# A change to a kernel

A Trainium2 kernel in Tile. Each change is traced through the code before it is run; then its result is given, and at the end why.

## The inputs

From the reference program:

~~~python
D_MODEL = 1024
BATCH = 1
SEQ = 256
DEPTH = 2
N_MIXERS = 2
N_ATTN_LAYERS = (DEPTH + 1) // 2
N_SSD_LAYERS = DEPTH // 2
MEM_LEN = 256
EPS = 1e-6
DA_HEAD_DIM = 64
DA_N_HEADS = D_MODEL // (2 * DA_HEAD_DIM)
DA_QK_WIDTH = DA_N_HEADS * 2 * DA_HEAD_DIM
DA_V_WIDTH = DA_N_HEADS * 2 * DA_HEAD_DIM
DA_IN_WIDTH = 2 * DA_QK_WIDTH + DA_V_WIDTH
Q_BLOCK = 128
ROPE_THETA = 10000.0
SSD_EXPAND = 2
SSD_D_INNER = SSD_EXPAND * D_MODEL
SSD_HEAD_DIM = 64
SSD_N_HEADS = SSD_D_INNER // SSD_HEAD_DIM
SSD_N_GROUPS = 8
SSD_HEADS_PER_GROUP = SSD_N_HEADS // SSD_N_GROUPS
SSD_D_STATE = 128
SSD_CONV_WIDTH = 4
SSD_CONV_DIM = SSD_D_INNER + 2 * SSD_N_GROUPS * SSD_D_STATE
SSD_IN_WIDTH = SSD_D_INNER + SSD_CONV_DIM + SSD_N_HEADS
SSD_CHUNK = 128
XA_N_HEADS = 4
XA_HEAD_DIM = D_MODEL // XA_N_HEADS
FFN_HIDDEN = 2816
kernel_name = "hybrid_diffattn_mamba2_macaron_memxattn"
~~~

## The kernel

This version passes the check below. Parts that the changes do not touch are left out, as marked.

~~~python
from contextlib import ExitStack
import concourse.bass as bass
import concourse.tile as tile
from concourse import mybir
from concourse._compat import with_exitstack
F32 = mybir.dt.float32
F32R = mybir.dt.float32r
BF16 = mybir.dt.bfloat16
I32 = mybir.dt.int32
AF = mybir.ActivationFunctionType
ALU = mybir.AluOpType
AX = mybir.AxisListType
P = 128
S = 256
# ... lines 15 to 18 left out
EPS = 1e-6
AHEAD = 2
T = dict(gate=5.5, hid=3.0, turn=1.3, row=5.0, rot=5.5, probs=(1.0, 4.0, 7.0, 10.0), tp=8.5, heads=4.5, otp=6.5,
         xprobs=5.0, xtp=5.5, xo=3.0, evac=1.5)
TWO_PI = 6.283185307179586
C_ID, C_TRIU, C_MASK, C_INV, C_W = 0, 128, 256, 384, 416
# ... lines 25 to 30 left out
def _pieces(step):
# ... lines 32 to 36 left out
    for _ in range(3):
        c = Fraction(_b12(float(t)))
        out.append(float(c / Fraction(step)))
# ... lines 40 to 42 left out
def trunk(ctx, tc, a, out):
    nc = tc.nc
    const = ctx.enter_context(tc.tile_pool(name="const", bufs=1))
# ... lines 46 to 50 left out
    sm = ctx.enter_context(tc.tile_pool(name="sm", bufs=3))
# ... lines 52 to 59 left out
    def work(name, n=512, dt=F32):
        return wk.tile([P, n], dt, name=name, tag="v" if n <= 256 else "w")
    ident = const.tile([P, P], F32, name="ident")
    nc.scalar.dma_start(ident, a["cst"][:, C_ID:C_ID + P])
    rows0 = const.tile([KT + 1, P], F32, name="rows0")
    nc.scalar.dma_start(rows0, a["rows0"])
    h = [[const.tile([P, 512], F32, name=f"h{t}{c}") for c in range(2)] for t in range(2)]
# ... lines 67 to 72 left out
    cst = const.tile([P, C_W - P], F32, name="cst")
    triu = cst[:, C_TRIU - P:C_TRIU]
    neghalf = const.tile([P, 16], F32, name="neghalf")
    nc.gpsimd.memset(neghalf, -0.5)
    class Pipe:
# ... lines 78 to 80 left out
        def after(self, us, f):
            self.q.append((self.t + us, f))
# ... lines 83 to 89 left out
        def when(self, us, cond, f):
            self.after(us, lambda: f() if cond() else self.when(0.6, cond, f))
# ... lines 92 to 100 left out
    pipe = Pipe()
    units = []
    written = []
    class W:
        def __init__(self, src, k0, nk, c0, n):
            self.src, self.k0, self.nk, self.c0, self.n = src, k0, nk, c0, n
            self.t = None
        def load(self, k=None, nk=None):
# ... lines 109 to 116 left out
            nc.sync.dma_start(self.t[:, k:k + nk, :], self.src[r0:r0 + nk * P, self.c0:self.c0 + self.n]
                              .rearrange("(k p) c -> p k c", p=P))
    class Gran:
        def __init__(self, k0, nk, *parts, eng=None):
            self.k0, self.nk, self.parts, self.eng = k0, nk, parts, eng or nc.vector
            self.hi = None
        def split(self):
# ... lines 124 to 130 left out
            for w, c0, n in self.parts:
                w.load()
                src = w.t[:, self.k0 - w.k0:self.k0 - w.k0 + self.nk, c0:c0 + n]
                hv = self.hi[:, :, o:o + n]
                nc.scalar.copy(hv, src)
                self.eng.tensor_tensor(self.lo[:, :, o:o + n], src, hv.bitcast(F32), op=ALU.subtract)
# ... lines 137 to 143 left out
    def use(gr):
        for g in gr:
            ready(g.at + AHEAD + 1)
            yield g
    def run_units():
        for gs, _ in units:
            for g in gs:
                g.at = len(grans)
                grans.append(g)
# ... lines 153 to 168 left out
    def proj(kind, src, c0, ncol, norm, name, fins, eng=None):
        nk = 2048 // ncol
        ws = [W(src, k, nk, c0, ncol) for k in range(0, KT, nk)]
        for i, fin in enumerate(fins):
            def run(*gr, fin=fin):
                ps = v2(acc(name))
                for g in use(gr):
                    for k in range(g.nk):
                        kt = g.k0 + k
                        xh, xl = pipe.need(norm.x, kt)
                        for j in range(2):
                            js = slice(j * P, (j + 1) * P)
                            flags = (kt == 0 and j == 0, kt == KT - 1 and j == 1)
                            if kind == "a":
                                mm3(ps[:, j, :], g.hi[:, k, js], g.lo[:, k, js], xh, xl, *flags)
                            else:
                                mm3(ps[:, j, :], xh[:, js], xl[:, js], g.hi[:, k, :], g.lo[:, k, :], *flags)
                        pipe.pe(0.72)
                fin(ps)
            units.append(([Gran(k, 4, (ws[k // nk], 256 * i, 256), eng=eng if k and not i else None) for k in (0, 4)], run))
    def wide(parts, norm, name, fin, eng=None, single=False):
        ws = [[W(src, k, 4, c0, n) for k in range(0, KT, 4)] for src, c0, n in parts]
        def run(*gr):
            ps = [acc(name) for _ in range(2)]
            for g in use(gr):
                for k in range(g.nk):
                    kt = g.k0 + k
                    xh, xl = pipe.need(norm.x, kt)
                    if single and kt < 4:
                        for i, (l, r) in enumerate(((xh, g.hi), (xl, g.hi), (xh, g.lo))):
                            for t in range(2):
                                nc.tensor.matmul(ps[t], lhsT=l[:, t * P:(t + 1) * P], rhs=r[:, k, :],
                                                 start=kt == 0 and i == 0, stop=False)
                        pipe.pe(1.36)
                        continue
                    for t in range(2):
                        ts = slice(t * P, (t + 1) * P)
                        mm3(ps[t], xh[:, ts], xl[:, ts], g.hi[:, k, :], g.lo[:, k, :], kt == 0, kt == KT - 1)
                        pipe.pe(0.68)
            fin(ps)
        cut = [(k, 1) for k in range(KT)] if single else ((0, 2), (2, 2), (4, 2), (6, 2))
        units.append(([Gran(k, nk, *((w[k // 4], 0, n) for w, (_, _, n) in zip(ws, parts)),
                            eng=eng if k in ((3, 5) if single else (6,)) else None) for k, nk in cut], run))
    def out_b(src, nkt, lhs, fin, both=False):
        banks = [[], []]
        def run(*gr, half):
            if not banks[half]:
                banks[half] += [acc("out") for _ in range(2)]
            for g in use(gr):
                for k in range(g.nk):
                    kt = g.k0 + k
                    for t in range(2):
                        xh, xl = pipe.need(lhs, kt)
                        ts = slice(t * P, (t + 1) * P)
                        mm3(banks[half][t], xh[:, ts], xl[:, ts], g.hi[:, k, :], g.lo[:, k, :], kt == 0, kt == nkt - 1)
                        pipe.pe(0.68)
                    if kt == nkt - 1:
                        fin(half, banks[half])
        ks = range(0, nkt, 4)
        for half, k0 in ([(c, k) for k in ks for c in range(2)] if both else [(c, k) for c in range(2) for k in ks]):
            nk = min(4, nkt - k0)
            w = W(src, k0, nk, half * 512, 512)
            for k in range(k0, k0 + nk, 2):
                units.append(([Gran(k, 2, (w, 0, 512))], lambda *gr, half=half: run(*gr, half=half)))
    def split_act(dst_hi, dst_lo, src, scale):
        if not isinstance(src, (list, tuple)):
            dst_hi, dst_lo, src, scale = [dst_hi], [dst_lo], [src], [scale]
        for h_, s_, c_ in zip(dst_hi, src, scale):
# ... lines 237 to 245 stand in the diff
    class Norm:
        def __init__(self, gcol, first=False):
            self.g = gcol
            self.first = first
            self.src = h
            self.x = []
            self.ss = sm.tile([P, 16], F32, name="nss", tag="nss")
            self.n = 0
        def square(self, c):
            for t in range(2):
                junk = work("sq")
                nc.scalar.activation(junk, h[t][c], AF.Square, accum_out=self.ss[:, 2 * c + t:2 * c + t + 1])
            self.n += 1
            if self.n == 2:
                s = sm.tile([P, 16], F32, name="nsum", tag="nsum")
                nc.vector.tensor_tensor(s[:, 0:2], self.ss[:, 0:2], self.ss[:, 2:4], op=ALU.add)
                self.col = rpow(s[:, 0:2], 1.0 / D, 2, "rcol")
                if self.first:
                    pipe.after(1.5, self.scaled)
        def scaled(self):
            self.src = [[slot("hn") for _ in range(2)] for _ in range(2)]
            for c in range(2):
                for t in range(2):
                    nc.scalar.activation(self.src[t][c], h[t][c], AF.Copy, scale=self.col[:, t:t + 1])
                pipe.after(1.5 + 1.5 * c, lambda c=c: self.turn(c))
        def flip(self, c, i):
            ps = v2(small_ps("xt"))
            for j in range(2):
                f = (2 * i + j) * P
                for t in range(2):
                    nc.tensor.transpose(ps[:, j, t * P:(t + 1) * P], self.src[t][c][:, f:f + P], ident)
            return ps
        def put(self, k, *pss):
            x = [tuple(xp.tile([P, S], F32R, name=n, tag=n) for n in ("xh", "xl")) for _ in pss]
            split_act([xh for xh, _ in x], [xl for _, xl in x], pss, [self.g[:, k + j:k + j + 1] for j in range(len(pss))])
            self.x += x
        def turn(self, c):
            for i in range(2):
                ps = self.flip(c, i)
                self.put(4 * c + 2 * i, ps[:, 0, :], ps[:, 1, :])
        def add(self, c):
            def go():
# ... lines 288 to 291 left out
    def v2(t, j=2):
        return t.rearrange("p (j t) -> p j t", j=j)
    def upd(scale, norm):
        def fin(c, ps):
            for t in range(2):
                if scale == 1.0:
                    nc.vector.tensor_tensor(h[t][c], ps[t], h[t][c], op=ALU.add)
                else:
                    nc.vector.scalar_tensor_tensor(h[t][c], ps[t], scale, h[t][c], op0=ALU.mult, op1=ALU.add)
            norm.add(c)
        return fin
    cols0 = const.tile([P, KT + 1], F32, name="cols0")
    def begin(norm):
        nc.scalar.activation(lam, neghalf[:, 0:4], AF.Silu)
# ... lines 306 to 319 left out
        for i in range(2):
            ps = norm.flip(0, i)
            for j in range(2):
                k = 2 * i + j
                norm.put(k, ps[:, j, :])
# ... lines 325 to 327 left out
        def second():
            a = [norm.flip(1, i) for i in range(2)]
            for k in (4, 5, 6, 7):
                norm.put(k, a[k // 2 - 2][:, k % 2, :])
# ... lines 332 to 334 left out
        pipe.after(9.5, lambda: [norm.square(c) for c in range(2)])
        pipe.after(8.0, load_params)
    first_norm = nrm = Norm(cols0)
    pos_i = const.tile([P, 2], I32, name="pos")
    rows12 = slot("rows12")[:, :2 * P].rearrange("p (i c) -> p i c", i=2)
    rowpos = {nm: r for nm, r, _ in _rows()}
    vec = const.tile([P, 96], F32, name="vec")
    dtb, alog, dsk = vec[:, 0:32], vec[:, 32:64], vec[:, 64:96]
# ... lines 343 to 346 left out
    memt = [const.tile([P, S], F32, name=f"mem{j}") for j in range(KT)]
    mcol = const.tile([P, 16], F32, name="mcol")
    mnat = [[None, None], [None, None]]
    cols1 = const.tile([P, P], F32, name="cols1")
    cols2 = const.tile([P, P], F32, name="cols2")
    cossin = const.tile([P, 4, 32], F32, name="cossin")
    cos, sin = cossin[:, 0:2, :], cossin[:, 2:4, :]
    lam = const.tile([P, 4], F32, name="lam")
    mask_bf = const.tile([P, 3 * P], BF16, name="mask_bf")
    id_bf = const.tile([P, P], BF16, name="id_bf")
# ... lines 357 to 365 left out
    def param_cols():
        for src, dst in ((rows12[:, 0, :], cols1), (rows12[:, 1, :], cols2)):
            ps = small_ps("pcol")
            nc.tensor.transpose(ps[:, :P], src, ident)
            nc.vector.tensor_copy(dst, ps[:, :P])
# ... lines 371 to 381 left out
    def mem_prep():
        mss = sm.tile([P, 16], F32, name="mss", tag="mss", bufs=1)
        for t in range(2):
            for c in range(2):
                junk = work("junkm", 512)
                nc.scalar.activation(junk, mnat[t][c], AF.Square, accum_out=mss[:, 2 * c + t:2 * c + t + 1])
        nc.vector.tensor_tensor(mss[:, 4:6], mss[:, 0:2], mss[:, 2:4], op=ALU.add)
        nc.vector.tensor_scalar(mcol[:, 2:4], mss[:, 4:6], 1.0 / D, EPS, op0=ALU.mult, op1=ALU.add)
        nc.gpsimd.tensor_tensor(mcol[:, 0:2], mcol[:, 2:4], neghalf[:, 0:2], op=ALU.pow)
        for t in range(2):
            for c in range(2):
                nc.scalar.activation(mnat[t][c], mnat[t][c], AF.Copy, scale=mcol[:, t:t + 1])
        def turn(j):
# ... lines 395 to 397 left out
            nc.scalar.copy(memt[j], ps[:, :S])
        for j in range(KT):
            pipe.after(6.0 + 1.0 * j, lambda j=j: turn(j))
    def lam_col():
        pr = work("lampr", 128).rearrange("p (c d) -> p c d", c=2)
        l4 = lqk.rearrange("p (c t) d -> p c t d", t=2)
        tc.keep_in_program_order(nc.vector.tensor_tensor(pr, l4[:, :, 0, :], l4[:, :, 1, :], op=ALU.mult))
        nc.vector.tensor_reduce(lam[:, 0:2], pr, axis=AX.X, op=ALU.add)
# ... lines 406 to 409 left out
    def rope_tables():
        def work(name, n):
            return sm.tile([P, 64], F32, name=name, tag=name, bufs=2)
        ang = work("ang", S)
# ... lines 414 to 419 left out
        tot = work("tot", S)
        rest = ang
        first = True
        for step in (2.0 ** 19, 2.0 ** 7, 2.0 ** -5):
            big = 1.5 * 2.0 ** 23 * step
            part = work("part", S)
            v.tensor_scalar(part, rest, big, big, op0=ALU.add, op1=ALU.subtract)
            nr = work("nrest", S)
# ... lines 428 to 430 left out
            f = work("frac", S)
            k = work("whole", S)
            v.tensor_scalar(f, part, c1, None, op0=ALU.mult)
            v.tensor_scalar(k, f, 12582912.0, 12582912.0, op0=ALU.add, op1=ALU.subtract)
            v.tensor_tensor(f, f, k, op=ALU.subtract)
            v.scalar_tensor_tensor(f, part, c2, f, op0=ALU.mult, op1=ALU.add)
            if first:
                v.scalar_tensor_tensor(tot, part, c3, f, op0=ALU.mult, op1=ALU.add)
                first = False
            else:
                v.scalar_tensor_tensor(f, part, c3, f, op0=ALU.mult, op1=ALU.add)
                v.tensor_tensor(tot, tot, f, op=ALU.add)
        v.scalar_tensor_tensor(tot, rest, 1.0 / TWO_PI, tot, op0=ALU.mult, op1=ALU.add)
        k = work("whole2", S)
        v.tensor_scalar(k, tot, 12582912.0, 12582912.0, op0=ALU.add, op1=ALU.subtract)
        v.tensor_tensor(tot, tot, k, op=ALU.subtract)
        neg = work("neg", S)
        v.scalar_tensor_tensor(neg, tot, -1.0, tot, op0=ALU.mult, op1=ALU.max)
        v.tensor_scalar(neg, neg, -1.0, 0.25, op0=ALU.mult, op1=ALU.add)
        v.tensor_scalar(tot, tot, TWO_PI, 3.1415925, op0=ALU.mult, op1=ALU.min)
        v.tensor_scalar(tot, tot, -3.1415925, None, op0=ALU.max)
        nc.scalar.activation(cos.rearrange("p t f -> p (t f)"), neg, AF.Sin, scale=TWO_PI)
        nc.scalar.activation(sin.rearrange("p t f -> p (t f)"), tot, AF.Sin)
    def ffn_hidden(nm, l, norm, extra=None):
        hid = []
        box = {}
        def gated(c, ps, n):
            def run():
                box[c] = [work("gs") for _ in range(2)]
                for t in range(2):
                    nc.scalar.activation(box[c][t][:, :n], ps[t][:, :n], AF.Silu, scale=norm.col[:, t:t + 1])
# ... lines 462 to 469 left out
        def up_fin(c, o=0, n=512):
            def fin(ps):
# ... lines 472 to 474 left out
                for t in range(2):
                    nc.vector.scalar_tensor_tensor(us[t][:, :n], ps[t][:, o:o + n], norm.col[:, t:t + 1], us[t][:, :n],
# ... lines 477 to 482 left out
        def turn(us, n):
            for i in range(0, n // P, 2):
                tp = v2(small_ps("htp"))
# ... lines 486 to 488 left out
                hi = v2(slot("hid_hi", F32R))
                lo = v2(slot("hid_lo", F32R))
                nc.scalar.copy(hi, tp)
                nc.vector.tensor_tensor(lo, tp, hi.bitcast(F32), op=ALU.subtract)
                for j in range(2):
                    hid.append((hi[:, j, :], lo[:, j, :]))
        wg, wu = a[nm + "_w_gate"][l], a[nm + "_w_up"][l]
        first = {} if units else dict(single=True, eng=nc.gpsimd)
        for c in range(HID // 512):
            wide([(wg, c * 512, 512)], norm, "gate", gate_fin(c), **first)
            first = {}
            wide([(wu, c * 512, 512)], norm, "up", up_fin(c))
        c = HID // 512
        wide([(wg, c * 512, 256), (wu, c * 512, 256)], norm, "gateup", up_fin(c, 256, 256))
        return hid
    def ffn(nm, l, norm, nxt, extra=None):
        hid = ffn_hidden(nm, l, norm, extra)
        out_b(a[nm + "_w_down"][l], NHT, hid, upd(0.5, nxt))
    def diff_attention(norm, nxt, kv):
        w_in = a["da_w_in"][0]
# ... lines 509 to 513 left out
        def tables():
            t = const.tile([P, 6, 32], F32, name="cossinr")
            for i in range(2):
                nc.vector.tensor_scalar(t[:, i, :], cos[:, i, :], norm.col[:, i:i + 1], None, op0=ALU.mult)
                nc.vector.tensor_scalar(t[:, 2 + i, :], sin[:, i, :], norm.col[:, i:i + 1], None, op0=ALU.mult)
            nc.vector.tensor_scalar(t[:, 4:6, :], t[:, 2:4, :], -1.0, None, op0=ALU.mult)
            tab["t"] = t
        def rope(ps, key):
            b4 = [P, 8, 2, 32]
            r = "p (h x f) -> p h x f"
            rot = []
            for t in range(2):
# ... lines 526 to 528 left out
                nc.vector.tensor_tensor(t1.rearrange(r, x=2, f=32), x, c.unsqueeze(1).unsqueeze(1).broadcast_to(b4), op=ALU.mult)
                o = t2.rearrange(r, x=2, f=32)
                b3 = [P, 8, 32]
                nc.vector.tensor_tensor(o[:, :, 0, :], x[:, :, 1, :], n.unsqueeze(1).broadcast_to(b3), op=ALU.mult)
                nc.vector.tensor_tensor(o[:, :, 1, :], x[:, :, 0, :], s.unsqueeze(1).broadcast_to(b3), op=ALU.mult)
                nc.gpsimd.tensor_tensor(t1, t1, t2, op=ALU.add)
                rot.append(t1)
            def turn():
                for i in range(2):
                    tp = v2(small_ps("qkt"))
# ... lines 539 to 542 left out
                    q = v2(slot("qk"))
                    nc.scalar.copy(q, tp)
# ... lines 545 to 559 left out
        def probs(c, j):
# ... lines 561 to 571 left out
            for b in range(2):
# ... lines 573 to 576 left out
                p = work("p", 384)
                nc.scalar.activation(p[:, 0:128], s[:, 0:128], AF.Exp, scale=0.125,
                                     bias=st[:, 4 + 2 * b:5 + 2 * b], accum_out=st[:, 8 + 2 * b:9 + 2 * b])
                nc.scalar.activation(p[:, 128:384], s[:, 128:384], AF.Exp, scale=0.125,
                                     bias=st[:, 5 + 2 * b:6 + 2 * b], accum_out=st[:, 9 + 2 * b:10 + 2 * b])
                ps.append(p)
            nc.vector.reciprocal(st[:, 12:16], st[:, 8:12])
            nc.vector.tensor_scalar(st[:, 14:16], st[:, 14:16], nlam, None, op0=ALU.mult)
            for qb, sl in ((0, slice(0, 128)), (1, slice(128, 384))):
                nc.vector.tensor_scalar(ps[0][:, sl], ps[0][:, sl], st[:, 12 + qb:13 + qb], None, op0=ALU.mult)
                nc.vector.scalar_tensor_tensor(ps[0][:, sl], ps[1][:, sl], st[:, 14 + qb:15 + qb], ps[0][:, sl],
                                               op0=ALU.mult, op1=ALU.add)
            def turn():
# ... lines 590 to 592 left out
                at = slot("at")[:, :384]
                nc.scalar.copy(at, tp[:, 0:384])
                ats[2 * c + j] = at
            pipe.after(T["tp"], turn)
        def v_fin(c0):
            def fin(pv):
                for c in range(c0, c0 + 2):
                    v = v2(slot("v"))
                    cs = slice((c - c0) * 256, (c - c0 + 1) * 256)
                    for t in range(2):
                        nc.scalar.activation(v[:, t, :], pv[t][:, cs], AF.Copy, scale=norm.col[:, t:t + 1])
                    pipe.when(T["heads"] + 1.5 * (c - c0), lambda c=c: {2 * c, 2 * c + 1} <= ats.keys(), lambda c=c, v=v: heads(c, v))
# ... lines 605 to 607 left out
        def heads(c, v):
            po = acc("po").rearrange("p (j q e) -> p j q e", j=2, q=2)
            for j in range(2):
                at = ats[2 * c + j]
                vs = v[:, :, j * P:(j + 1) * P]
                nc.tensor.matmul(po[:, j, 0, :], lhsT=at[:, 0:128], rhs=vs[:, 0, :], start=j == 0, stop=False)
                nc.tensor.matmul(po[:, j, 1, :], lhsT=at[:, 128:256], rhs=vs[:, 0, :], start=False, stop=False)
                nc.tensor.matmul(po[:, j, 1, :], lhsT=at[:, 256:384], rhs=vs[:, 1, :], start=False, stop=j == 1)
            ss = sm.tile([P, 16], F32, name="ss", tag="ss")
            pof = po.rearrange("p j q e -> p (j q) e")
            for i in range(4):
                junk = work("junk", S)
                nc.scalar.activation(junk[:, :P], pof[:, i, :], AF.Square, accum_out=ss[:, i:i + 1])
            rc = rpow(ss[:, 0:4], 1.0 / P, 4, "orc")
            on = work("on").rearrange("p (i e) -> p i e", i=4)
            nc.vector.tensor_tensor(on, pof, rc[:, 0:4].unsqueeze(2).broadcast_to([P, 4, P]), op=ALU.mult)
            def turn():
# ... lines 625 to 630 left out
                for j in range(2):
                    ot[2 * c + j] = (hi[:, j * S:(j + 1) * S], lo[:, j * S:(j + 1) * S])
            pipe.after(T["otp"], turn)
        for c in range(2):
            wide([(w_in, c * 512, 512)], norm, "q", proj_fin(("q", c)))
            wide([(w_in, 1024 + c * 512, 512)], norm, "k", proj_fin(("k", c)))
        for c in range(2):
            wide([(w_in, 2048 + c * 512, 512)], norm, "v", v_fin(2 * c))
        kv.k_units(kv.k_split, cs=(0,))
        out_b(a["da_w_out"][0], KT, ot, upd(1.0, nxt), both=True)
    def split2(src, name):
        hi = v2(slot(name + "_hi", F32R))
        lo = v2(slot(name + "_lo", F32R))
        nc.scalar.copy(hi, src)
        nc.vector.tensor_tensor(lo, src, hi.bitcast(F32), op=ALU.subtract)
        return hi, lo
    class MemKV:
# ... lines 648 to 655 left out
        def prep(self):
            self.x.clear()
            for j in range(KT):
                if j % 2 == 0:
                    mh, ml = slot("mh", F32R), slot("ml", F32R)
                xh, xl = (m[:, j % 2 * S:(j % 2 + 1) * S] for m in (mh, ml))
                split_act(xh, xl, memt[j], self.g[:, j:j + 1])
                self.x.append((xh, xl))
        def k_units(self, then=None, cs=(0, 2)):
            def fin(c):
                def run(ps):
# ... lines 667 to 670 left out
                    k = v2(slot("mk"))
                    pipe.after(T["evac"], lambda: nc.scalar.copy(k, ps))
                    self.k[c] = k
                return run
            for c in cs:
                proj("a", a["xa_w_kv"][self.l], c * 256, 512, self, "mk", [fin(c), fin(c + 1)])
    def cross_attention(l, norm, kv, nxt):
# ... lines 678 to 680 left out
        def q_fin(c):
            def fin(ps):
# ... lines 683 to 686 left out
                if not sq:
                    sq.append(sm.tile([P, 16], F32, name="xsq", tag="xsq", bufs=2))
                    nc.vector.tensor_scalar(sq[0][:, 0:2], norm.col[:, 0:2], 0.0625, None, op0=ALU.mult)
# ... lines 690 to 692 left out
        def probs(c, q):
            sc = v2(acc("xs"))
# ... lines 695 to 702 left out
            p = v2(work("xp"))
            for qb in range(2):
                nc.scalar.activation(p[:, qb, :], sc[:, qb, :], AF.Exp, scale=sq[0][:, qb:qb + 1],
                                     bias=st[:, 2 + qb:3 + qb], accum_out=st[:, 4 + qb:5 + qb])
# ... lines 707 to 709 left out
            def turn():
                tp = v2(small_ps("xtp"))
                for m in range(2):
                    for qb in range(2):
                        nc.tensor.transpose(tp[:, m, qb * P:(qb + 1) * P], p[:, qb, m * P:(m + 1) * P], ident)
                pts[c] = split2(tp, "xpt")
            pipe.after(T["xtp"], turn)
        def v_fin(c0):
            def fin(ps):
                vs = {c: (v2(slot("mv_hi", F32R)), v2(slot("mv_lo", F32R))) for c in (c0, c0 + 1)}
                def part(c, t):
                    return ps[t][:, (c - c0) * 256:(c - c0 + 1) * 256]
                for t in range(2):
                    for c in vs:
                        nc.scalar.copy(vs[c][0][:, t, :], part(c, t))
                    for c in vs:
                        nc.vector.tensor_tensor(vs[c][1][:, t, :], part(c, t), vs[c][0][:, t, :].bitcast(F32), op=ALU.subtract)
                for c, (vh, vl) in vs.items():
                    pipe.when(T["xo"] + 1.0 * (c - c0), lambda c=c: c in pts, head(c, vh, vl))
            return fin
        def head(c, vh, vl):
            def run():
                po = v2(acc("xo"))
                for e in range(2):
                    for m in range(2):
                        es = slice(e * P, (e + 1) * P)
                        mm3(po[:, e, :], vh[:, m, es], vl[:, m, es], pts[c][0][:, m, :], pts[c][1][:, m, :],
                            e == 0 and m == 0, e == 1 and m == 1)
                hi, lo = split2(po, "xo")
                for e in range(2):
                    ot[2 * c + e] = (hi[:, e, :], lo[:, e, :])
            return run
        if l == 0:
            kv.k_units(kv.k_split, cs=(2,))
        for c in (0, 2):
            proj("a", a["xa_w_q"][l], c * 256, 512, norm, "xq", [q_fin(c), q_fin(c + 1)])
        for c in (0, 2):
            wide([(a["xa_w_kv"][l], 1024 + c * 256, 512)], kv, "mv", v_fin(c))
        out_b(a["xa_w_o"][l], KT, ot, upd(1.0, nxt), both=True)
    def ssd(norm, nxt, kv):
        w_in = a["ssd_w_in"][0]
        gn = cols1[:, rowpos["ssd_gnorm"]:rowpos["ssd_gnorm"] + 16]
        cb_ = cols1[:, rowpos["ssd_conv_b"]:rowpos["ssd_conv_b"] + 32]
        d32 = [P, 2, 32]
        dt = const.tile(d32, F32, name="dt")
        av = const.tile(d32, F32, name="av")
# ... lines 756 to 761 stand in the diff
        yt = [None] * 16
        S_ = [{} for _ in range(8)]
        evac = T["evac"]
        def z0_dt_unit():
            w, w2 = W(w_in, 0, KT, 0, 256), W(w_in, 0, KT, 6144, 32)
            def run(*gr):
                ps = [acc("zdt")[:, :288] for _ in range(2)]
                for g in use(gr):
                    for k in range(g.nk):
                        kt = g.k0 + k
                        for t in range(2):
                            xh, xl = pipe.need(norm.x, kt)
                            mm3(ps[t], xh[:, t * P:(t + 1) * P], xl[:, t * P:(t + 1) * P],
                                g.hi[:, k, :], g.lo[:, k, :], kt == 0, kt == KT - 1)
                            pipe.pe(0.4)
                def then():
                    zs0 = v2(slot("zs"))
                    for t in range(2):
                        nc.scalar.copy(zs0[:, t, :], ps[t][:, 0:256])
                    held.append(zs0)
                    dt_steps([p[:, 256:288] for p in ps])
                pipe.after(evac, then)
            units.append(([Gran(k, n, (w, 0, 256), (w2, 0, 32)) for k, n in ((0, 3), (3, 3), (6, 2))], run))
        def dt_steps(pd):
            xd = const.tile(d32, F32, name="dtx")
            u = const.tile(d32, F32, name="dtu")
            s = const.tile(d32, F32, name="dts")
            s2 = const.tile(d32, F32, name="dts2")
            nega = const.tile([P, 32], F32, name="nega")
            for t in range(2):
                v.tensor_tensor(xd[:, t, :], pd[t], dtb, op=ALU.add)
            v.scalar_tensor_tensor(u, xd, -1.0, xd, op0=ALU.mult, op1=ALU.min)
            nc.scalar.activation(nega, alog, AF.Exp)
            def second():
                nc.scalar.activation(u, u, AF.Exp)
                pipe.after(1.0, third)
            def third():
                v.tensor_scalar(s, u, 2.0, None, op0=ALU.add)
                v.reciprocal(s, s)
                v.tensor_tensor(s, s, u, op=ALU.mult)
                v.tensor_tensor(s2, s, s, op=ALU.mult)
                v.tensor_scalar(dt, s2, 2.0 / 17, None, op0=ALU.mult)
                for c in (15, 13, 11, 9, 7, 5, 3):
                    v.scalar_tensor_tensor(dt, dt, 2.0 / c, s2, op0=ALU.add, op1=ALU.mult)
# ... lines 806 to 811 stand in the diff
            pa = small_ps("acs")
            nc.tensor.matmul(pa[:, 0:64], lhsT=triu, rhs=av.rearrange("p t h -> p (t h)"), start=True, stop=False)
            nc.tensor.matmul(pa[:, 64:96], lhsT=triu[:, P - 1:P].broadcast_to([P, P]), rhs=av[:, 0, :],
                             start=False, stop=True)
            pt = small_ps("acst")
            for c in range(2):
                nc.tensor.matmul(pt[0:32, c * P:(c + 1) * P], lhsT=av[:, c, :], rhs=triu, start=c == 0, stop=c == 1)
            def out_of_psum():
                acst = const.tile([32, 2, P], F32, name="acst")
                v.tensor_copy(acst, pt[0:32, 0:2 * P].rearrange("p (c l) -> p c l", c=2))
                v.tensor_copy(acs, pa[:, 0:64].rearrange("p (t h) -> p t h", t=2))
                v.tensor_tensor(dte, pa[:, 64:96], acs[:, 0, :], op=ALU.subtract)
                scr = dram.tile([32, 2, P], F32, name="scr")
                nc.sync.dma_start(scr, acst)
                def exps():
                    nc.scalar.activation(eacs, acs[:, 1, :], AF.Exp)
                    nc.scalar.activation(dte, dte, AF.Exp)
                pipe.after(1.5, exps)
                def spread(g):
                    for c in range(2):
# ... lines 832 to 842 stand in the diff
            for r in range(4):
# ... lines 844 to 849 stand in the diff
            o = v2(slot(name))
            def tap(k, j):
# ... lines 852 to 858 stand in the diff
                for k in (2, 1, 0):
# ... lines 860 to 871 stand in the diff
            return t.unsqueeze(2).broadcast_to([P, 4, 64])
# ... lines 873 to 884 stand in the diff
            hs = slice(4 * g, 4 * g + 4)
            s = S_[g]
            def xs_fin(ps):
# ... lines 888 to 903 stand in the diff
                for c in range(2):
                    cs = slice(c * P, (c + 1) * P)
# ... lines 906 to 914 stand in the diff
            def turn_x():
                tx = v2(small_ps("tx"))
                for t in range(2):
                    for j in range(2):
                        nc.tensor.transpose(tx[:, t, j * P:(j + 1) * P], s["xs"][:, j, t * P:(t + 1) * P], ident)
                def go():
                    xn = v2(slot("xn"))
                    nc.scalar.copy(xn, tx)
                    xd = v2(slot("xd"))
                    r24 = "p t (r e) -> p t r e"
                    bh = [P, 2, 4, 64]
                    nc.gpsimd.tensor_tensor(xd.rearrange(r24, r=4), xn.rearrange(r24, r=4),
                                            dt[:, :, hs].unsqueeze(3).broadcast_to(bh), op=ALU.mult)
# ... lines 928 to 936 stand in the diff
                nc.tensor.matmul(pst, lhsT=s["bn"], rhs=s["xe"], start=True, stop=True)
                py = v2(acc("py"))
                for c in range(2):
                    for r in range(4):
                        e = slice(r * 64, (r + 1) * 64)
                        nc.tensor.matmul(py[:, c, e], lhsT=E[g, c][:, r, :], rhs=s["xd"][:, c, e],
                                         start=c == 0 and r == 0, stop=c == 1 and r == 3)
                def go():
                    s["st"] = work("state", S)
                    nc.scalar.copy(s["st"], pst)
                    s["y"] = v2(slot("y"))
                    v.tensor_tensor(s["y"], py, s["xn"], op=ALU.add)
                    pipe.when(2.5, lambda: "zs" in s, state)
                pipe.after(evac, go)
            def state():
                pof = small_ps("pof")[:, :S]
                nc.tensor.matmul(pof, lhsT=s["c"][:, P:2 * P], rhs=s["st"], start=True, stop=True)
                y = s["y"]
                ss = sm.tile([P, 16], F32, name="yss", tag="ss")
# ... lines 956 to 962 stand in the diff
                    for t in range(2):
                        junk = work("junk", S)
                        nc.scalar.activation(junk, y[:, t, :], AF.Square, accum_out=ss[:, t:t + 1])
                def scale():
                    for t in range(2):
# ... lines 968 to 974 stand in the diff
                ty = v2(small_ps("ty"))
                for j in range(2):
                    for t in range(2):
                        nc.tensor.transpose(ty[:, j, t * P:(t + 1) * P], s["y"][:, t, j * P:(j + 1) * P], ident)
                def go():
                    hi = v2(slot("y_hi", F32R))
                    lo = v2(slot("y_lo", F32R))
                    js = range(2)
                    split_act([hi[:, j, :] for j in js], [lo[:, j, :] for j in js], [ty[:, j, :] for j in js],
                              [gn[:, 2 * g + j:2 * g + j + 1] for j in js])
                    for j in js:
                        yt[2 * g + j] = (hi[:, j, :], lo[:, j, :])
                pipe.after(0.7, go)
            crosses[g] = cross
            return xs_fin, z_fin
        written.append(len(units))
        kv.k_units(cs=(0,))
        z0_dt_unit()
        kv.k_units(cs=(2,))
        for i in range(4):
# ... lines 995 to 1006 stand in the diff
        y = h
        fn = []
        fss = sm.tile([P, 16], F32, name="fss", tag="fss", bufs=1)
        def final_gain():
            for c in range(2):
                fn.append(slot("fn"))
                nc.gpsimd.dma_start(fn[c], a["vec"][352 + c * 512:352 + (c + 1) * 512].partition_broadcast(P))
        hid = ffn_hidden("ffn2", 1, norm, {4: final_gain})
        def mms(o, t, g, k, cs, kt, stop):
            xh, xl = pipe.need(hid, kt)
            ts = slice(t * P, (t + 1) * P)
            mm3(o, xh[:, ts], xl[:, ts], g.hi[:, k, cs], g.lo[:, k, cs], kt == 0, stop)
            pipe.pe(0.68 * (cs.stop - cs.start) / 512)
        def evac(o, t, q):
            yv = y[t][q // 2][:, q % 2 * 256:q % 2 * 256 + 256]
            nc.vector.scalar_tensor_tensor(yv, o, 0.5, yv, op0=ALU.mult, op1=ALU.add)
            junk = work("junk", S)
            nc.vector.scalar_tensor_tensor(junk, yv, 1.0, yv, op0=ALU.mult, op1=ALU.mult,
                                           accum_out=fss[:, 4 * t + q:4 * t + q + 1])
            if q == 2:
                nc.vector.tensor_reduce(fss[:, 8 + t:9 + t], fss[:, 4 * t:4 * t + 3], axis=AX.X, op=ALU.add)
                nc.vector.tensor_scalar(fss[:, 8 + t:9 + t], fss[:, 8 + t:9 + t], 1.0 / D, EPS,
                                        op0=ALU.mult, op1=ALU.add)
            rc = fss[:, 12 + t:13 + t]
            if q == 3:
                nc.vector.scalar_tensor_tensor(fss[:, 10 + t:11 + t], fss[:, 4 * t + 3:4 * t + 4], 1.0 / D,
                                               fss[:, 8 + t:9 + t], op0=ALU.mult, op1=ALU.add)
                nc.gpsimd.tensor_tensor(rc, fss[:, 10 + t:11 + t], neghalf[:, 0:1], op=ALU.pow)
            gain = fn[q // 2][:, q % 2 * 256:q % 2 * 256 + 256]
            if q < 3:
                nc.vector.tensor_tensor(yv, yv, gain, op=ALU.mult)
                return
            cols = out[0, t * P:(t + 1) * P, :].rearrange("p (q c) -> p q c", q=4)
            quarter = [y[t][i // 2][:, i % 2 * 256:i % 2 * 256 + 256] for i in range(4)]
            nc.vector.scalar_tensor_tensor(yv, yv, rc, gain, op0=ALU.mult, op1=ALU.mult)
            nc.sync.dma_start(cols[:, 3, :], yv)
            for i in (0, 1):
                nc.scalar.activation(quarter[i], quarter[i], AF.Copy, scale=rc)
                nc.scalar.dma_start(cols[:, i, :], quarter[i])
            nc.vector.tensor_scalar(quarter[2], quarter[2], rc, None, op0=ALU.mult)
            nc.sync.dma_start(cols[:, 2, :], quarter[2])
        for half in range(2):
            banks = {}
            def run(*gr, half=half, banks=banks):
                ready(gr[-1].at + AHEAD)
                last_ = gr[-1].k0 + gr[-1].nk == NHT
                keys = [(0, 0, 512)] + ([(1, 0, 256), (1, 256, 512)] if half else [(1, 0, 512)])
                for t, c0, c1 in keys:
# ... lines 1055 to 1061 left out
                    if last_:
                        for q in range((c1 - c0) // 256):
                            evac(b[:, q * 256:(q + 1) * 256], t, 2 * half + c0 // 256 + q)
            cuts = [4, 4, 4, 4, 6] if half else [4, 4, 4, 4, 4, 2]
            k0 = 0
            for nk in cuts:
                ws = {k: W(a["ffn2_w_down"][1], k, min(4, k0 + nk - k), half * 512, 512) for k in range(k0, k0 + nk, 4)}
                units.append(([Gran(k, 2, (ws[k0 + (k - k0) // 4 * 4], 0, 512)) for k in range(k0, k0 + nk, 2)], run))
# ... lines 1070 to 1087 left out
def _rows():
    out, r = [], 0
    for nm, n in (("ffn1_norm", 16), ("mix_norm", 16), ("xa_norm", 16), ("xa_mem_norm", 16), ("ffn2_norm", 16),
                  ("ssd_gnorm", 16), ("ssd_conv_b", 32), ("ssd_conv_w", 128)):
        out.append((nm, r, n))
# ... lines 1093 to 1115 left out
def kernel(**inputs):
# ... lines 1117 to 1123 left out
    out = nc.dram_tensor("out_0_dram", (1, S, D), F32, kind="ExternalOutput").ap()
# ... lines 1125 to 1128 left out
~~~

## The check

Each version is built for the chip and then run in the instruction-level simulator with its race detector on. The run must end, and the outputs must be finite and agree with the reference within bounds. A version can fail by a data race, a semaphore race, a deadlock, NaN or inf, wrong values, a read of memory that it has not written, or a refusal by the build. The simulator fills memory that was never written with NaN and refuses most reads of bytes that still belong to an earlier tile. Tile gives a tile its slot at its first write; tiles of one tag take their slots in the order in which the code first writes them, while other ready work may be reordered; a deadlock over slots is found when the kernel is built.

## Change 1, to the kernel above

~~~diff
--- before.py
+++ after.py
@@ -237,9 +237,9 @@
             nc.scalar.activation(h_, s_, AF.Copy, scale=c_)
         for h_, l_, s_, c_ in zip(dst_hi, dst_lo, src, scale):
             nc.vector.scalar_tensor_tensor(l_, s_, c_, h_.bitcast(F32), op0=ALU.mult, op1=ALU.subtract)
-    def rpow(src, scale, n, name):
+    def rpow(src, scale, n, name, eps=EPS):
         m = sm.tile([P, 16], F32, name="msq", tag="msq")
-        nc.vector.tensor_scalar(m[:, :n], src, scale, EPS, op0=ALU.mult, op1=ALU.add)
+        nc.vector.tensor_scalar(m[:, :n], src, scale, eps, op0=ALU.mult, op1=ALU.add)
         c = sm.tile([P, 16], F32, name=name, tag=name)
         nc.gpsimd.tensor_tensor(c[:, :n], m[:, :n], neghalf[:, :n], op=ALU.pow)
         return c
@@ -756,6 +756,7 @@
         acs = const.tile(d32, F32, name="acs")
         eacs = const.tile([P, 32], F32, name="eacs")
         dte = const.tile([P, 32], F32, name="dte")
+        dskh = const.tile([P, 32], F32, name="dskh")
         E = {}
         held = []
         v = nc.vector
@@ -806,6 +807,8 @@
                 v.scalar_tensor_tensor(dt, dt, 2.0, s, op0=ALU.add, op1=ALU.mult)
                 v.scalar_tensor_tensor(dt, xd, 0.0, dt, op0=ALU.max, op1=ALU.add)
                 v.scalar_tensor_tensor(av, dt, -1.0, nega.unsqueeze(1).broadcast_to(d32), op0=ALU.mult, op1=ALU.mult)
+                v.tensor_scalar(dt, dt, 0.5, None, op0=ALU.mult)
+                v.tensor_scalar(dskh, dsk, 0.5, None, op0=ALU.mult)
                 pipe.after(5.0, sums)
             pipe.after(1.0, second)
         def sums():
@@ -832,11 +835,11 @@
                         E[g, c] = slot("E").rearrange("p (r l) -> p r l", r=4)
                         nc.sync.dma_start(E[g, c], scr[4 * g:4 * g + 4, c, :].partition_broadcast(P))
                 for g in range(8):
-                    pipe.after(0.5 if g < 4 else 24.0 + 7.0 * (g - 4), lambda g=g: spread(g))
+                    at = 45.0 * (g // 2) + (0.0, 6.0 if g == 7 else 20.0)[g % 2]
+                    pipe.after(max(0.5, at - 18.0), lambda g=g: spread(g))
                     for c in range(2):
-                        i = 2 * g + c
-                        pipe.after(6.0 + 1.3 * i if g < 4 else 33.0 + 4.0 * (i - 8), lambda g=g, c=c: decay(g, c))
-                    pipe.after((14.0, 16.0, 33.5, 36.0, 67.5, 70.0, 72.5, 75.0)[g], lambda g=g: decay2(g))
+                        pipe.after(max(6.0, at - 6.0) + 1.5 * c, lambda g=g, c=c: decay(g, c))
+                    pipe.after(max(9.0, at - 2.0), lambda g=g: decay2(g))
             pipe.after(0.7, out_of_psum)
         def decay(g, c):
             e = E[g, c]
@@ -844,6 +847,7 @@
                 i = 4 * g + r
                 nc.scalar.activation(e[:, r, :], e[:, r, :], AF.Relu, scale=-1.0, bias=acs[:, c, i:i + 1])
         def decay2(g):
+            print("decay2", g, pipe.t)
             for c in range(2):
                 nc.scalar.activation(E[g, c], E[g, c], AF.Exp, scale=-1.0)
         def conv(ps, ch, name, wait):
@@ -852,7 +856,8 @@
                 return cols2[:, k * 32 + ch[j]:k * 32 + ch[j] + 1]
             def taps():
                 for j in range(2):
-                    nc.scalar.activation(o[:, j, :], ps[:, j, :], AF.Copy, scale=tap(3, j))
+                    nc.scalar.activation(o[:, j, :], ps[:, j, :], AF.Identity, scale=tap(3, j),
+                                         bias=cb_[:, ch[j]:ch[j] + 1])
                 for j in range(2):
                     pipe.after(1.5 * j, lambda j=j: others(j))
             def others(j):
@@ -860,12 +865,20 @@
                     d = 3 - k
                     v.scalar_tensor_tensor(o[:, j, d:], ps[:, j, :S - d], tap(k, j), o[:, j, d:],
                                            op0=ALU.mult, op1=ALU.add)
-            def silu():
-                for j in range(2):
-                    nc.scalar.activation(o[:, j, :], o[:, j, :], AF.Silu, bias=cb_[:, ch[j]:ch[j] + 1])
             pipe.after(evac, taps)
-            pipe.after(wait, silu)
+            pipe.after(wait, lambda: silu2(o, o, o, v))
             return o
+        def silu2(dst, src, keep, eng):
+            th = work("th")
+            if isinstance(src, list):
+                for t in range(2):
+                    nc.scalar.activation(th[:, t * S:(t + 1) * S], src[t], AF.Tanh, scale=0.5)
+                for t in range(2):
+                    v.scalar_tensor_tensor(dst[:, t, :], th[:, t * S:(t + 1) * S], 1.0, src[t], op0=ALU.add, op1=ALU.mult)
+            else:
+                th = v2(th)
+                nc.scalar.activation(th, src, AF.Tanh, scale=0.5)
+                eng.scalar_tensor_tensor(dst, th, 1.0, keep, op0=ALU.add, op1=ALU.mult)
         def r4(t):
             return t.rearrange("p (r e) -> p r e", r=4)
         def b4(t):
@@ -873,12 +886,12 @@
         def bc_fin(i, which):
             def fin(ps):
                 ch = (16 if which == "b" else 24) + 2 * i
-                t = conv(ps, (ch, ch + 1), which, 12.3 if which == "b" else 6.7)
+                t = conv(ps, (ch, ch + 1), which, 6.5)
                 for j in range(2):
                     g = 2 * i + j
                     S_[g][which] = t[:, j, :]
                     if which == "c":
-                        pipe.after(10.0 + 2.5 * j, crosses[g])
+                        pipe.after(10.0 + (6.0 if i == 3 else 18.0) * j, crosses[g])
             return fin
         crosses = {}
         def group(g):
@@ -888,16 +901,16 @@
                 s["xs"] = conv(ps, (2 * g, 2 * g + 1), "xs", 6.5)
                 if g == 0:
                     s["zs"] = held.pop()
-                    pipe.after(6.5, lambda: nc.scalar.activation(s["zs"], s["zs"], AF.Silu))
+                    pipe.after(1.0, lambda: silu2(s["zs"], s["zs"], s["zs"], v))
                 pipe.after(9.5, turn_x)
             def z_fin(ps):
                 zs = v2(slot("zs"))
                 def go():
-                    for t in range(2):
-                        nc.scalar.activation(zs[:, t, :], ps[t], AF.Silu)
+                    silu2(zs, ps, None, v)
                     s["zs"] = zs
                 pipe.after(evac, go)
             def cross():
+                print("cross", g, pipe.t)
                 tb = small_ps("tb")
                 nc.tensor.transpose(tb[:, 0:P], s["b"][:, 0:P], ident)
                 pcb = small_ps("pcb").rearrange("p (c l) -> p c l", l=P)
@@ -906,9 +919,10 @@
                     nc.tensor.matmul(pcb[:, c, :], lhsT=s["b"][:, cs], rhs=s["c"][:, cs], start=c == 0, stop=c == 1)
                 def go():
                     s["bn"] = work("bn", P)
-                    nc.scalar.copy(s["bn"], tb[:, 0:P])
+                    nc.scalar.mul(s["bn"], tb[:, 0:P], 0.5)
                     cbm = work("cbm", S).rearrange("p (c l) -> p c l", c=2)
-                    v.tensor_tensor(cbm, pcb[:, 0:2, :], triu.unsqueeze(1).broadcast_to([P, 2, P]), op=ALU.mult)
+                    v.scalar_tensor_tensor(cbm, pcb[:, 0:2, :], 0.25, triu.unsqueeze(1).broadcast_to([P, 2, P]),
+                                           op0=ALU.mult, op1=ALU.mult)
                     for c in range(2):
                         v.tensor_tensor(E[g, c], E[g, c], cbm[:, c, :].unsqueeze(1).broadcast_to([P, 4, P]), op=ALU.mult)
                 pipe.after(evac, go)
@@ -928,9 +942,9 @@
                     xe = work("xe", S)
                     nc.gpsimd.tensor_tensor(r4(xe), r4(xd[:, 0, :]), b4(dte[:, hs]), op=ALU.mult)
                     nc.gpsimd.tensor_tensor(xn.rearrange(r24, r=4), xn.rearrange(r24, r=4),
-                                            dsk[:, hs].unsqueeze(1).unsqueeze(3).broadcast_to(bh), op=ALU.mult)
+                                            dskh[:, hs].unsqueeze(1).unsqueeze(3).broadcast_to(bh), op=ALU.mult)
                     s.update(xn=xn, xd=xd, xe=xe)
-                    pipe.after(8.5, inner)
+                    pipe.when(8.5, lambda: "bn" in s, inner)
                 pipe.after(evac, go)
             def inner():
                 pst = small_ps("pst")[:, :S]
@@ -956,7 +970,7 @@
                 rc = []
                 def gate():
                     yo = work("yo", S)
-                    v.tensor_tensor(r4(yo), r4(pof), b4(eacs[:, hs]), op=ALU.mult)
+                    v.scalar_tensor_tensor(r4(yo), r4(pof), 0.5, b4(eacs[:, hs]), op0=ALU.mult, op1=ALU.mult)
                     v.tensor_tensor(y[:, 1, :], y[:, 1, :], yo, op=ALU.add)
                     v.tensor_tensor(y, y, s["zs"], op=ALU.mult)
                 def square():
@@ -968,7 +982,7 @@
                         nc.scalar.activation(y[:, t, :], y[:, t, :], AF.Copy, scale=rc[0][:, t:t + 1])
                 pipe.after(evac, gate)
                 pipe.after(evac + 4.5, square)
-                pipe.after(evac + 7.0, lambda: rc.append(rpow(ss[:, 0:2], 1.0 / 256, 2, "yrc")))
+                pipe.after(evac + 7.0, lambda: rc.append(rpow(ss[:, 0:2], 1.0 / 256, 2, "yrc", 4 * EPS)))
                 pipe.after(evac + 10.0, scale)
                 pipe.after(evac + 13.0, turn_y)
             def turn_y():
@@ -995,12 +1009,18 @@
             fx, fz = zip(group(2 * i), group(2 * i + 1))
             proj("a", w_in, 4096 + 256 * i, 256, norm, "b", [bc_fin(i, "b")])
             proj("a", w_in, 5120 + 256 * i, 256, norm, "c", [bc_fin(i, "c")])
-            proj("a", w_in, 2048 + 512 * i, 512, norm, "xs", fx)
+            def xs(j):
+                proj("a", w_in, 2048 + 512 * i + 256 * j, 256, norm, "xs", [fx[j]])
+            xs(0)
+            if i == 3:
+                xs(1)
             if i == 0:
                 proj("b", w_in, 256, 256, norm, "z", [lambda ps, f=fz[1]: f([ps[:, t, :] for t in range(2)])])
             else:
                 wide([(w_in, 512 * i, 512)], norm, "z",
                      lambda ps, fz=fz: [f([p[:, j * 256:(j + 1) * 256] for p in ps]) for j, f in enumerate(fz)])
+            if i < 3:
+                xs(1)
         out_b(a["ssd_w_out"][0], 16, yt, upd(1.0, nxt), both=True)
         written.append(len(units))
     def last(norm):
~~~

### Trace

1. Hunks in order.
- `rpow` gains `eps=EPS`, used in the `msq` tile.
- New const tile `dskh` [128,32].
- `dt` is halved after `av`, and `dskh` gets 0.5·`dsk`.
- `spread`, `decay` and `decay2` get new times built on `at`. These touch `slot("E")` and its DMA.
- A print goes into `decay2`.
- `conv` adds the bias in the first tap (`AF.Identity`). `silu` becomes `silu2`, with a `th` work tile (tag "w").
- `bc_fin` waits 6.5, and the odd `cross` is delayed by 18 or 6.
- The z gate goes through `silu2`. A print goes into `cross`.
- `bn` is scaled 0.5 and `cbm` 0.25. `dskh` replaces `dsk`.
- `inner` waits for `bn`. `yo` is scaled 0.5, and the y norm uses `4 * EPS`.
- The xs projections are split and moved around z.

2. Scale algebra. `(tanh(x/2)+1)*x` is 2·silu(x), so `xs`, `b`, `c` and `zs` all double.
- `xd` = 2xs·(dt/2) is right, and `xn` with `dskh` is right.
- `pcb` is 4×, closed by 0.25. `bn` is 2×, closed by 0.5.
- `pof` carries the doubled `c`, closed by the 0.5 in `yo`.
- `y` times the doubled `zs` is 2y, so its mean square is 4× and 4·EPS is added. The power -0.5 then gives half the factor, and the product is exact.

3. Does halving `dt` damage the decays? `av` is formed in the line before, and `acs`, `dte` and `eacs` come from `av`. The only printed later reader of `dt` is the `xd` multiply. The order is safe, and `dskh` is written in `third`, long before `turn_x`.

4. Operands. `scalar_tensor_tensor(dst[:, t, :], th..., 1.0, src[t])` has one PSUM tensor input. The same holds for `cbm` (in0 `pcb`, in1 `triu`) and `yo` (in0 `pof`). A second PSUM input would read as zeros on VectorE (the Trainium skill, "PSUM — Partial Sum Buffer"), but none appears. The z callers pass lists in both forms. `held.pop()` gives a tile and takes the else branch, where `v2(th)` matches [128,2,256].

5. Conv order. `taps` is at 1.5, `others` at 1.5 and 3.0 after it, so the last is at about 4.5. `silu2` is at 6.5. The b and c waits now equal the one xs already had, and the bias enters once.

6. Is `E` finished before `cross` multiplies into it? These are Python callbacks queued by `pipe.t`, and they alone decide the program order in which the same bytes are changed. The required order is spread, relu, exp, then multiply. The times must be worked out.

7. Clock. The printed advances are `pipe.pe(0.72)` per kt in `proj`, so 5.76 per fin, and `pipe.pe(0.68)` twice per kt in `wide`, so 10.88. Zero is the end of `z0_dt_unit`. With each callback taken to run exactly when due, `then` is at 1.5, `second` at 2.5, `third` at 3.5, `sums` at 8.5 and `out_of_psum` at 9.2. On this count all E times hang on 9.2.

8. Crosses. `k_units(cs=(2,))` ends at 11.52. Trip i=0: b ends at 17.28 and c at 23.04. `cross(0)` is at 33.04 and `cross(1)` at 51.04. Their `go` callbacks run 1.5 later. `decay2(0)` is at 9.2+9=18.2 and `decay2(1)` at 27.2. Both are in time.

9. Trip i=1 starts at 40.32 (five fins of 5.76), and c ends at 51.84. `go` for g=2 is at 63.34 and for g=3 at 81.34. `decay2` is at 9.2+43=52.2 and 9.2+63=72.2. In time, but the margin has dropped to about 10.

10. Trips i=1 and i=2 cost 4·5.76+10.88=33.92 each, while `at` advances 45 per pair. Trip i=2 starts at 74.24, and c ends at 85.76. `go` for g=4 is at 97.26 against `decay2(4)` at 97.2, a tie to within one step. `go` for g=5 is at 85.76+28+1.5=115.26, while `decay2(5)` is at 9.2+108=117.2. The multiply precedes the exp.

11. Trip i=3 starts at 108.16, and c ends at 119.68. `go` for g=6 is at 131.18 and for g=7 at 137.18. `spread(6)` is at 126.2 and `spread(7)` at 132.2, so the keys exist. But `decay(6)` is at 138.2 and 139.7 and `decay2(6)` at 142.2. `decay(7)` is at 144.2 and `decay2(7)` at 148.2. For both groups the raw broadcast is multiplied by `cbm`, then goes through Relu and Exp.

12. Does anything repair or delay this? `pipe.when(8.5, lambda: "bn" in s, inner)` tests only `bn`, not the decays. Nothing printed in `cross` tests E. Tile would order the accesses faithfully in the written order, so no race arises and the result is simply the wrong formula. The old schedule put `decay2(6)` at 9.2+72.5=81.7, far before the same cross at 129.68. That slack is now gone.

13. Result at `inner`. For g=6: xs ends at 125.44, `turn_x` is at 134.94, `go` at 136.44 and `inner` at 144.94. So `py` reads exp(-relu(...)) of a wrong product, bounded by 1 but without the causal mask or the C·B factor. For g=5 the exp takes -(relu·cbm), which can be positive. Overflow depends on input sizes that are not shown. The later per-group norm would keep finite garbage at unit scale.

14. Limit of the count: `Pipe`'s body is only partly printed. If it adds time elsewhere during these trips, about 11 more microseconds by group 6 would restore the order. No printed call in the ssd units does so, as `norm.x` is already built there.

15. Slots. `th` is first written next to its use and released after the multiply. Ring counts for "w" and E are left out, and later `spread` calls shorten E lifetimes. No cycle is visible.

16. Weighing. The scaling algebra closes. On the printed clock, groups 5, 6 and 7 are multiplied by `cbm` before their exp on every hardware schedule. The forecast is finite wrong values, with overflow in group 5 second, and a pass only if the unprinted clock adds time beyond its printed advances.

Verdict before the run: it gives wrong values (chance of passing: 35 in 100).

### Result

The version produced NaN or inf.

~~~text
NonfiniteError: dt.float32@E_8163_set:[[512, 128], [1, 512]]_acted has 191 nonfinite elements, 0.29144287109375%
~~~

## Trying a fix

Step 10 found it. In `E_8163`, 191 of 65536 elements, 0.291 percent, overflow in the `AF.Exp` of `decay2` on `cbm`-multiplied E. The repair must put every `decay2` before its `cross`: 34.0 per pair restores the lead, and a condition on `cross` secures it.

~~~diff
--- before.py
+++ after.py
@@ -759,4 +759,5 @@
         dskh = const.tile([P, 32], F32, name="dskh")
         E = {}
+        decayed = set()
         held = []
         v = nc.vector
@@ -836,5 +837,5 @@
                         nc.sync.dma_start(E[g, c], scr[4 * g:4 * g + 4, c, :].partition_broadcast(P))
                 for g in range(8):
-                    at = 45.0 * (g // 2) + (0.0, 6.0 if g == 7 else 20.0)[g % 2]
+                    at = 34.0 * (g // 2) + (0.0, 6.0 if g == 7 else 20.0)[g % 2]
                     pipe.after(max(0.5, at - 18.0), lambda g=g: spread(g))
                     for c in range(2):
@@ -851,4 +852,5 @@
             for c in range(2):
                 nc.scalar.activation(E[g, c], E[g, c], AF.Exp, scale=-1.0)
+            decayed.add(g)
         def conv(ps, ch, name, wait):
             o = v2(slot(name))
@@ -892,5 +894,5 @@
                     S_[g][which] = t[:, j, :]
                     if which == "c":
-                        pipe.after(10.0 + (6.0 if i == 3 else 18.0) * j, crosses[g])
+                        pipe.when(10.0 + (6.0 if i == 3 else 18.0) * j, lambda g=g: g in decayed, crosses[g])
             return fin
         crosses = {}
~~~

On the printed clock `decay2` for groups 5, 6 and 7 now falls at 95.2, 109.2 and 115.2, before multiplies at 115.26, 131.18 and 137.18, so each Exp is at most 1. E tiles are held longer than with 45.0, about eight at once, but the passing schedule held more. The remaining risk is a slot deadlock or a wrong value hidden until now; the scale algebra closes, so a pass is likelier. Chance of passing: 77 in 100.

The patched version passed the check.

The pass confirms the cause; the patched version was not run on a chip. The patch cures the fault. "must put every `decay2` before its `cross`" is too strict: it need only precede the multiply in `go`. The `decayed` condition never waits on the printed clock, and no run tested either half alone. The 45.0 spacing is given up, so later groups hold E longer. `decay` still relies on times alone to follow `spread`.

## Why change 1 failed

After the Relu `E` is nonnegative, so `AF.Exp, scale=-1.0` gives at most 1; a signed `cbm` multiplied in between removes that bound. Tile preserves dependencies in the written order, which the `pipe` times set. Before the change, the early times of `decay2` kept each Exp ahead of its multiply, with no condition to enforce it. A chip would execute the same wrong arithmetic (not run).

The trace in hindsight. Steps 10 to 12 found the cause; step 13 stopped short and the ranking in step 16 went wrong. Step 13 saw that group 5's exponent "can be positive" and said, correctly, "Overflow depends on input sizes that are not shown". It then turned to the later norm, which "would keep finite garbage", without estimating the products. Step 5 has a harmless slip: `others` runs 0 and 1.5 after `taps`, so the last is at about 3.0, not 4.5, still before `silu2` at 6.5.

The printed code shows an exponent with no printed bound: the Relu value is a difference of `acs` sums over up to 128 positions, and `cbm` is a 128-state dot product of either sign. An fp32 exp overflows above about 88, and one such element among group 5's two 65,536-element tiles suffices. The printed code does not prove that size, but it makes overflow a leading risk. A later norm cannot help, since the run stopped at the nonfinite intermediate.

Step 16 placed this below finite wrong values, although group 5's Exp is written earlier, at 117.2 against 142.2 and 148.2. On the printed clock the order of groups 6 and 7 was a second fault of the same kind; the patched version lacks it. The arithmetic of the recounted times in steps 7 to 11 holds only with each callback taken to run exactly when due.

To carry over. When callback delays or unit order change, recompute for each group the written order of in-place steps on one tile. If a signed multiply can fall between a Relu and `Exp` with `scale=-1.0`, weigh overflow in that intermediate before final wrong values.
